# A change to a kernel

A Trainium2 kernel in Tile. Each change is traced through the code before it is run; then its result is given, and at the end why.

## The inputs

From the reference program:

~~~python
D_MODEL = 1024
BATCH = 1
SEQ = 512
DEPTH = 1
N_GROUPS = 4
GROUP_WIDTH = D_MODEL // N_GROUPS
HEAD_DIM = 64
GROUP_HEADS = GROUP_WIDTH // HEAD_DIM
CONV_CH = GROUP_WIDTH
CONV_WIDTH = 3
NSA_HEADS = GROUP_HEADS
CMP_LEN = 32
CMP_STRIDE = 16
SLC_LEN = 64
N_SLC = 16
WINDOW = 512
CMP_HIDDEN = GROUP_WIDTH
MLA_HEADS = GROUP_HEADS
Q_LORA = 3 * GROUP_WIDTH // 4
KV_LORA = GROUP_WIDTH // 2
NOPE_DIM = HEAD_DIM
ROPE_DIM = HEAD_DIM // 2
V_DIM = HEAD_DIM
ROPE_THETA = 10000.0
SB_HEADS = GROUP_HEADS
N_BUCKETS = 32
MAX_DISTANCE = 128
D_FF = 4 * D_MODEL
Q_BLOCK = 128
EPS = 1e-6
A_SIZES = [CONV_CH] * 3
NSA_SIZES = [NSA_HEADS * HEAD_DIM] + [HEAD_DIM] * 6 + [3 * NSA_HEADS]
MLA_SIZES = [Q_LORA, KV_LORA, ROPE_DIM]
SB_SIZES = [SB_HEADS * HEAD_DIM] * 3
IN_SIZES = A_SIZES + NSA_SIZES + MLA_SIZES + SB_SIZES
IN_COLS = sum(IN_SIZES)
f32 = jnp.float32
MEM_LEN = 256
HG_HEADS = 4
HG_KEY_DIM = 128
HG_VAL_DIM = 128
HG_KW = HG_HEADS * HG_KEY_DIM
HG_CHUNK = 64
def setup_inputs(seed=0):
    out = dict(first_inputs(seed))
    for name, value in second_inputs(seed + 1).items():
        if name != "x":
            out[name + "_2"] = value
    return out
def setup_inputs(seed=0):
    import zlib
    import numpy as np
    out = dict(_drawn_inputs(seed))
    spreads = {}
    factors = {'conv_b': 6.658,
     'nsa_q_norm': 8.0,
     'nsa_k_norm': 8.0,
     'mla_q_a_norm': 7.111,
     'mla_kv_norm': 5.164,
     'mla_q_norm': 7.855,
     'mla_k_norm': 7.165,
     'out_norm_w': 3.592,
     'norm2_w': 3.543,
     'norm_mix_2': 8.0,
     'lower_bounds_2': 8.0,
     'hg_norm_2': 8.0,
     'attn_sink_2': 8.0,
     'norm_mem_2': 8.0,
     'norm_mem_kv_2': 8.0,
     'norm_ffn_2': 20.468,
     'conv_b_2': 56.433,
     'final_norm_2': 8.039}
    for name, (base, spread) in spreads.items():
        noise = np.random.default_rng([zlib.crc32(name.encode()), seed]).standard_normal(out[name].shape)
        drawn = base * np.exp(spread * noise) if base else spread * noise
        out[name] = __import__('jax').numpy.asarray(drawn.astype(out[name].dtype))
    for name, factor in factors.items():
        out[name] = (out[name] * factor).astype(out[name].dtype)
    return out
~~~

## The kernel

This version passes the check below. Parts that the changes do not touch are left out, as marked.

~~~python
import math
from contextlib import ExitStack
import numpy as np
import concourse.bacc as bacc
import concourse.bass as bass
import concourse.tile as tile
from concourse import mybir
from concourse.bass_utils import run_bass_kernel_spmd
F32 = mybir.dt.float32
F32R = mybir.dt.float32r
U8 = mybir.dt.uint8
I32 = mybir.dt.int32
AF = mybir.ActivationFunctionType
OP = mybir.AluOpType
AX = mybir.AxisListType
PSUM = bass.MemoryType.PSUM
DRAM = bass.MemoryType.DRAM
P = 128
S = 512
D = 1024
NT = S // P
# ... lines 22 to 30 left out
def shape_constants():
    c = {}
    ident = np.eye(P, dtype=np.float32)
# ... lines 34 to 118 left out
class HL:
    def __init__(self, hi, lo):
        self.hi, self.lo = hi, lo
    def __getitem__(self, ix):
        return HL(self.hi[ix], self.lo[ix])
class Kern:
# ... lines 125 to 135 left out
    def T(self, pool, shape, dt, tag, bufs=None):
        self.n += 1
        if "mem" in self.dbgd or self.memlog is not None:
            sz = 4
            for d in shape[1:]:
                sz *= d
            self.memlog.setdefault(id(pool), {})[tag] = (sz, bufs)
        kw = {} if bufs is None else {"bufs": bufs}
        return pool.tile(list(shape), dt, name=f"{tag}_{self.n}", tag=tag, **kw)
# ... lines 145 to 147 left out
    def vec(self, name, p=P):
        o, n = VEC[name]
        return self.vecs[:p, o:o + n]
    def mm3(self, out, a, b, start=True, stop=True, skip=False):
        mm = self.nc.tensor.matmul
        mm(out, a.hi, b.hi, start=start, stop=False, skip_group_check=skip)
        mm(out, a.hi, b.lo, start=False, stop=False, skip_group_check=skip)
        mm(out, a.lo, b.hi, start=False, stop=stop, skip_group_check=skip)
    def split(self, hl, src, scale=None, lo_eng=None, hi_eng=None):
        nc = self.nc
        if scale is None:
            nc.scalar.activation(hl.hi, src, AF.Copy)
            (lo_eng or nc.vector).tensor_sub(hl.lo, src, hl.hi.bitcast(F32))
        else:
            nc.scalar.activation(hl.hi, src, AF.Copy, scale=scale)
            nc.vector.scalar_tensor_tensor(hl.lo, src, scale, hl.hi.bitcast(F32),
                                           op0=OP.mult, op1=OP.subtract)
    def hl(self, pool, shape, tag, bufs=None):
        return HL(self.T(pool, shape, F32R, tag + "h", bufs), self.T(pool, shape, F32R, tag + "l", bufs))
# ... lines 167 to 192 left out
    def wunit(self, w, r0, nk, segs):
# ... lines 194 to 199 left out
        raw, hi, lo = (self.T(self.wp, [P, 1024], dt, tg, bufs)[:, :nk * n].rearrange("p (k c) -> p k c", c=n)
# ... lines 201 to 223 left out
    def ps(self, tag):
        if tag == "mm":
            return self.T(self.mmp, [P, 512], F32, tag, 4)
        if tag not in self.tags:
            tag = self.spare
        return self.T(self.axp, [P, 512], F32, tag, self.tags[tag])
    def tproj_g(self, H, w, segs, evac, N=S, row_order=None, r0=0, nxt=None):
        KT = len(H)
# ... lines 232 to 236 left out
        for ui, u in enumerate(units):
            nk = min(2, KT - u)
# ... lines 239 to 251 left out
    def nproj_g(self, H, w, segs, evac, ntok=NT, nxt=None):
        KT = len(H)
# ... lines 254 to 257 left out
        for ui, u in enumerate(units):
            nk = min(2, KT - u)
# ... lines 260 to 326 left out
        self.split(nm.H[k], x, scale=nm.w[:, k:k + 1])
# ... lines 328 to 387 left out
    def setup(self):
        nc, tc, ctx, A = self.nc, self.tc, self.ctx, self.A
        self.cp = cp = ctx.enter_context(tc.tile_pool(name="cp", bufs=1))
        self.xp = ctx.enter_context(tc.tile_pool(name="xp", bufs=1))
        self.sp = ctx.enter_context(tc.tile_pool(name="sp", bufs=2))
        self.wp = ctx.enter_context(tc.tile_pool(name="wp", bufs=3))
        self.hp = ctx.enter_context(tc.tile_pool(name="hp", bufs=1))
# ... lines 395 to 400 left out
        self.ident = cm[:, 0:P]
# ... lines 402 to 460 left out
    def mixers1(self):
        nc, tc, A = self.nc, self.tc, self.A
        w = A["w_in"][0]
        self.phase(L=2, pT=1, o=1)
        with tc.tile_pool(name="xin", bufs=1) as xin:
# ... lines 466 to 478 left out
        with tc.tile_pool(name="mx", bufs=1) as mp:
            self.mp = mp
            self.yT = [None] * 8
            sqk = [None] * 4
# ... lines 483 to 488 left out
            qN = self.T(mp, [P, NT, 256], F32, "qN")
            svN = self.T(mp, [P, NT, 256], F32, "svN")
            def ev_qv(t, b):
                nc.scalar.activation(qN[:, t, :], b[:, :256], AF.Copy, scale=nm.rs[:, t:t + 1])
                nc.vector.tensor_scalar(svN[:, t, :], b[:, 256:512], nm.rs[:, t:t + 1], None, op0=OP.mult)
# ... lines 494 to 497 left out
            def side():
# ... lines 499 to 510 left out
                def ev_kv(t, b):
                    nc.scalar.activation(kvN[:, t, :], b, AF.Copy, scale=nm.rs[:, t:t + 1])
                yield from self.nproj_g(nm.H, w, [(1152, 268)], ev_kv, nxt=(w, 0, 2, [(1420, 352)]))
                self.nsa_norms(mp, qN, kvN)
            def side2():
                def ev_ncv(t, b):
                    nc.scalar.activation(ncv[:, t, :], b, AF.Copy, scale=nm.rs[:, t:t + 1])
# ... lines 518 to 522 left out
                self.group_out(ySB, 3, "pT")
# ... lines 524 to 529 left out
                for h in range(4):
                    hd.append(self.mla_head(h, st["mla"]))
# ... lines 532 to 535 left out
                for k in (6, 7, 0):
                    self.yH[k] = HL(self.T(mp, [P, S], F32R, "mla_p", 3), self.T(mp, [P, S], F32R, "mla_t", 3))
                self.yH[1] = self.hl(mp, [P, S], "cB", 1)
                for k in (6, 7, 0, 1):
                    self.operand(k, slice(0, S))
                yield from self.residual_g(self.yH, A["w_out"][0], row_order=[3, 0], nxt=(A["w_out"][0], 256, 2, [(0, 512)]))
            hd = []
            self.fq.append(side())
            heads = [self.sb_head(mp, h, sqk, svN, ySB) for h in range(4)]
# ... lines 545 to 564 left out
            n = self.nsa_prep(mp, qN, st["kvN"])
# ... lines 566 to 575 left out
            self.operand(2, slice(0, S))
            self.operand(3, slice(0, S))
            self.drain()
            self.group_out(yM, 2, "pT", direct=True)
# ... lines 580 to 582 left out
    def rotary_tables(self):
# ... lines 584 to 594 left out
        nc.vector.tensor_scalar(ni, ang, 1.0 / (2.0 * math.pi), None, op0=OP.mult)
# ... lines 596 to 598 left out
        for c in (c1, c2, c3):
            nc.vector.scalar_tensor_tensor(ang, nf, -c, ang, op0=OP.mult, op1=OP.add)
        for sgn in (1.0, -1.0):
            nc.vector.tensor_scalar(nf, ang, sgn, math.pi, op0=OP.mult, op1=OP.is_gt)
            nc.vector.scalar_tensor_tensor(ang, nf, -sgn * 2.0 * math.pi, ang, op0=OP.mult, op1=OP.add)
# ... lines 604 to 608 left out
        nc.vector.tensor_scalar(self.rS[:, :, 0:8], self.rS[:, :, 8:16], -1.0, None, op0=OP.mult)
        nc.vector.scalar_tensor_tensor(nf, ang, -1.0, ang, op0=OP.mult, op1=OP.max)
        nc.vector.tensor_scalar(nf, nf, -1.0, 0.5 * math.pi, op0=OP.mult, op1=OP.add)
        keep(nc.scalar.activation(self.rC[:, :, 8:16], nf, AF.Sin))
        nc.vector.tensor_copy(self.rC[:, :, 0:8], self.rC[:, :, 8:16])
    def group_stats(self, pool, yN, g, n=NT):
# ... lines 615 to 620 left out
        for t in range(n):
            nc.vector.tensor_scalar(yN[:, t, :], yN[:, t, :], rs[:, t:t + 1], None, op0=OP.mult)
    def group_out(self, yN, g, tag, direct=False, t0=0, t1=NT):
        nc = self.nc
        cols = slice(t0 * P, t1 * P)
        for c in range(2):
            b = self.ps(tag)
            for t in range(t1 - t0):
                nc.tensor.transpose(b[:, t * P:(t + 1) * P], yN[:, t, c * P:(c + 1) * P], self.ident)
# ... lines 630 to 632 left out
            else:
                if self.yT[k] is None:
                    self.yT[k] = self.T(self.mp, [P, S], F32, f"yT{k}")
                nc.scalar.activation(self.yT[k][:, cols], b[:, :(t1 - t0) * P], AF.Copy)
    def operand(self, k, cols, src=None):
        if self.yH[k] is None:
            self.yH[k] = self.hl(self.hp, [P, S], f"H{ {2: 6, 3: 7}.get(k, k)}", 1)
        self.split(self.yH[k][:, cols], self.yT[k][:, cols] if src is None else src,
                   scale=self.vec("on")[:, k:k + 1])
    def junk(self, pool):
        return self.T(pool, [P, 256], F32, "junk", 1)
    def attend(self, pool, logits, nk, v, o, s, tags=("sba", "sbe", "pT"), bound=None, done=None):
        nc = self.nc
        st = {}
        def first():
            L = logits()
            nm = self.T(pool, [P, 1], F32, tags[0] + "m", 6)
            nc.vector.tensor_reduce(nm, L[:, :nk], axis=AX.X, op=OP.max, negate=True)
# ... lines 651 to 653 left out
            nc.scalar.activation(p[:, :nk], L[:, :nk], AF.Exp, bias=nm, accum_out=s())
        def second():
            b = self.ps(tags[2])
            for t in range(nk // P):
                nc.tensor.transpose(b[:, t * P:(t + 1) * P], st["p"][:, t * P:(t + 1) * P], self.ident)
            pT = st["pT"] = self.T(pool, [P, 512], F32, tags[1], 3)
            self.evn += 1
            if self.evn % 2:
                nc.scalar.activation(pT[:, :nk], b[:, :nk], AF.Copy)
            else:
                nc.vector.tensor_copy(pT[:, :nk], b[:, :nk])
        def third():
            nt = nk // P
            for t in range(nt):
                nc.tensor.matmul(o(), st["pT"][:, t * P:(t + 1) * P], v(t), start=(t == 0), stop=(t == nt - 1))
            if done is not None:
                done()
        return first, second, third
    def trans_hl(self, pool, tiles, rows, scale, tag, bufs=1, ps="tr"):
        nc = self.nc
        b = self.ps(ps)
        for t, a in enumerate(tiles):
            nc.tensor.transpose(b[:rows, t * P:(t + 1) * P], a, self.ident)
        n = len(tiles) * P
# ... lines 678 to 683 stand in the diff
        hs = slice((h % 2) * 64, (h % 2) * 64 + 64)
        q, k = sqk[h // 2], sqk[2 + h // 2]
        bank = {0: 0, 1: 1, 2: 2, 3: 1}
        widths = [512, 512, 256]
        def R(kt, t, q0=None):
            o = 384 if kt == 3 else 0
            q0 = kt if q0 is None else q0
            return t[bank[kt]][:, o + (q0 - kt) * P: o + (NT - kt) * P]
# ... lines 692 to 695 left out
        def first():
            st["z"] = z = [self.ps('L'), self.ps('L'), self.ps('pT')]
            for kt in (0, 1, 3, 2):
                self.mm3(R(kt, z), k[hs, kt * P:(kt + 1) * P], q[hs, kt * P:S], start=(kt != 3), stop=True, skip=True)
            st["hi"], st["lo"] = [], []
            for i in range(3):
# ... lines 702 to 704 left out
                nc.scalar.activation(e, e, AF.Exp, scale=-1.0)
# ... lines 706 to 708 left out
                hl = self.hl(mp, [P, 512], "sbL", 3)
                self.split(hl[:, :n], e)
                st["hi"].append(hl.hi)
                st["lo"].append(hl.lo)
        def second():
            z = st["z"]
            for kt in range(NT):
                for m, j in [(self.trir, kt)] + [(self.negr, j) for j in range(kt + 1, NT)]:
                    for src in (st["hi"], st["lo"]):
                        nc.tensor.matmul(R(kt, z, j), m, R(j, src), start=False, stop=True, skip_group_check=True)
            st["a"] = []
            for i in range(3):
# ... lines 721 to 723 left out
                st["a"].append(a)
        def third():
# ... lines 726 to 730 left out
            nc.scalar.activation(ySB[:, :, h * 64:(h + 1) * 64], ov, AF.Copy)
        return first, second, third
    def conv(self, mp, nm, w):
        nc = self.nc
        v = [None] * 2
        def ev_cu(c, b):
# ... lines 737 to 744 left out
            cw = self.vec(f"cw{c}")
            y = self.yT[c] = self.T(self.mp, [P, S], F32, f"yT{c}", 1)
            nc.vector.tensor_scalar(y, v[c], cw[:, 2:3], self.vec("cb")[:, c:c + 1], op0=OP.mult, op1=OP.add)
            for sh in (1, 2):
                nc.vector.scalar_tensor_tensor(y[:, sh:], v[c][:, :S - sh], cw[:, 2 - sh:3 - sh], y[:, sh:],
                                               op0=OP.mult, op1=OP.add)
# ... lines 751 to 775 left out
    def nsa_norms(self, mp, qN, kvN):
        nc = self.nc
        ss = self.T(mp, [P, NT, 6], F32, "nss", 1)
        for t in (0, 2):
            sq = self.T(mp, [P, 2, 256], F32, "ev", 2)
            nc.scalar.activation(sq, qN[:, t:t + 2], AF.Square)
            nc.vector.tensor_reduce(ss[:, t:t + 2, 0:4], sq.rearrange("p t (h d) -> p t h d", d=64), axis=AX.X, op=OP.add)
        kview = kvN[:, :, 0:256].rearrange("p t (b c) -> p t b c", b=2)[:, :, :, 0:64]
        sqk = self.T(mp, [P, NT, 2, 64], F32, "ev", 2)
        nc.scalar.activation(sqk, kview, AF.Square)
        nc.vector.tensor_reduce(ss[:, :, 4:6], sqk, axis=AX.X, op=OP.add)
        rr = self.T(mp, [P, NT, 6], F32, "nrr", 1)
        self.rsqrt_mean(mp, rr, ss, 1.0 / 64, "nrr")
        for t in range(NT):
            qv = qN[:, t, :].rearrange("p (h d) -> p h d", d=64)
            nc.vector.tensor_mul(qv, qv, rr[:, t, 0:4].unsqueeze(2).to_broadcast([P, 4, 64]))
        for br in range(2):
            kb = kview[:, :, br, :]
            nc.vector.tensor_mul(kb, kb, rr[:, :, 4 + br:5 + br].to_broadcast([P, NT, 64]))
    def nsa_prep(self, mp, qN, kvN):
# ... lines 796 to 801 left out
        b = self.ps('pT')
# ... lines 803 to 810 left out
        TB = []
        for hp in range(2):
            Tf = self.T(mp, [P, 2, 256], F32, "sba", 3)
            nc.sync.dma_start(Tf, bass.AP(scr.tensor, scr.offset + hp * 2 * OHN + 1, [[1, P], [OHN, 2], [1, 256]]))
            tb = self.hl(mp, [P, 2, 256], "sbL", 3)
            self.split(tb, bass.AP(Tf.tensor, Tf.offset + 255, [Tf.ap[0], [256, 2], [-1, 256]]))
# ... lines 817 to 820 left out
                nc.gpsimd.tensor_copy(Tc[:, i, 2 * hp:2 * hp + 2, n0:n1 + 1],
                                      bass.AP(Tf.tensor, Tf.offset + 16 * (14 - s0),
                                              [Tf.ap[0], [256, 2], [-16, n1 - n0 + 1]]))
                if n0 > 0:
                    nc.gpsimd.memset(Tc[:, i, 2 * hp:2 * hp + 2, :n0], 0.0)
        kview = kvN[:, :, 0:256].rearrange("p t (b c) -> p t b c", b=2)[:, :, :, 0:64]
        wq = self.T(mp, [P, 1], F32, "wq8", 1)
        nc.vector.tensor_scalar(wq, self.vec("nsaq"), 0.125, None, op0=OP.mult)
# ... lines 829 to 835 stand in the diff
            nc.gpsimd.tensor_copy(kd[:, :, 0, :], kview[:, :, br, :])
            nc.gpsimd.tensor_copy(kd[:, :, 1, :], kview[:, :, br, :])
            self.fill(3)
            kT.append(self.trans_hl(mp, [kd[:, t].rearrange("p a d -> p (a d)") for t in range(NT)], P,
                                    self.vec(f"nsak{br + 1}"), f"sqk{2 + br}", ps="pT"))
        g = self.T(mp, [P, NT, 12], F32, "ng", 1)
        nc.scalar.activation(g, kvN[:, :, 256:268], AF.Exp, scale=-1.0)
        nc.vector.tensor_scalar(g, g, 1.0, None, op0=OP.add)
        nc.vector.reciprocal(g, g)
        gv = g.rearrange("p t (h b) -> p t b h", b=3)
        return qT, kT, gv, TB, Tc
    def nsa_units(self, mp, qts, kvN, prep, out):
        nc = self.nc
        qT, kT, gv, TB, Tc, kcT, vbd = prep
        units = []
        def nop():
            pass
        def tile_units(qt):
            qs = slice(qt * P, (qt + 1) * P)
            nk = (qt + 1) * P
# ... lines 856 to 863 stand in the diff
                nc.vector.tensor_reduce(mc, lc, axis=AX.X, op=OP.max)
                nc.vector.tensor_scalar(mc, mc, -1.0e20, None, op0=OP.max)
                nc.vector.tensor_sub(lc, lc, mc.unsqueeze(2).to_broadcast([P, 4, 32]))
                nc.scalar.activation(lc, lc, AF.Exp)
                sc = self.T(mp, [P, 4], F32, "nsc", 2)
                nc.vector.tensor_reduce(sc, lc, axis=AX.X, op=OP.add)
                nc.vector.tensor_scalar(sc, sc, 1.0e-30, None, op0=OP.max)
                nc.vector.reciprocal(sc, sc)
                nc.vector.tensor_mul(sc, sc, gv[:, qt, 0, :])
                nc.vector.tensor_mul(lc, lc, sc.unsqueeze(2).to_broadcast([P, 4, 32]))
            def c_second():
                b = self.ps('pT')
                nc.tensor.transpose(b[:, :P], st["lc"].rearrange("p h n -> p (h n)"), self.ident)
                pc = st["pc"] = self.T(mp, [P, P], F32, "npc", 1)
                nc.scalar.activation(pc, b[:, :P], AF.Copy)
            def c_third():
                oc = self.ps('pT')
                nc.tensor.matmul(oc[:, :256], st["pc"], vbd, start=True, stop=True)
                st["y"] = self.T(mp, [P, 1, 256], F32, "yq", 2)
                nc.scalar.activation(st["y"][:, 0, :], oc[:, :256], AF.Copy)
            def o(br, h):
                if "ov" not in st:
                    st["ov"] = self.ps('o').rearrange("p (b h d) -> p b h d", b=2, h=4)
                return st["ov"][:, br, h, :]
            def s(br, h):
                if "s" not in st:
# ... lines 890 to 898 stand in the diff
                    Lb, tb = L[:, nk - 256:nk], TB[h]
                nc.tensor.matmul(Lb, self.identr, tb.hi, start=False, stop=True, skip_group_check=True)
                nc.tensor.matmul(Lb, self.identr, tb.lo, start=False, stop=True, skip_group_check=True)
                return L
            def done():
                cf = self.T(mp, [P, 2, 4], F32, "ncf", 2)
                nc.vector.reciprocal(cf, st["s"])
                nc.vector.tensor_mul(cf, cf, gv[:, qt, 1:3, :])
# ... lines 907 to 909 left out
                for br in range(2):
                    nc.gpsimd.tensor_add(y, y, ob[:, br].rearrange("p h d -> p (h d)"))
                self.group_stats(mp, st["y"], 1, 1)
            group = (lambda: None, lambda: self.group_out(st["y"], 1, "pT", t0=qt, t1=qt + 1),
                     lambda: None)
            units.append((c_first, nop, nop))
            first = len(units)
            for br in range(2):
                for h in range(4):
                    vo = 64 + br * 128
                    units.append(self.attend(mp, lambda br=br, h=h: logits(br, h), nk,
                                             lambda t, vo=vo: kvN[:, t, vo:vo + 64], lambda br=br, h=h: o(br, h),
                                             lambda br=br, h=h: s(br, h), done=done if (br, h) == (1, 3) else None))
            units.insert(first + 4, (nop, c_second, c_third))
            return group
        for i, qt in enumerate(qts):
# ... lines 926 to 932 left out
    def compress_hidden(self, mp, AK, AV, out, nxt):
        nc, A = self.nc, self.A
        hid = self.ps('mm')
        for t, (src, off) in enumerate(((AK, 0), (AV, 1))):
            blk = self.T(mp, [P, 16, 32], F32, "ev", 2)
            nc.gpsimd.memset(blk[:, :, 31:32], 0.0)
            for half in range(2):
                v = src[:, 16 * half:16 * half + 496].rearrange("p (n l) -> p l n", l=16)
                v = v.rearrange("p (l two) n -> p l two n", two=2)[:, :, off, :]
                ps = self.vec(f"pos{t}")[:, 8 * half:8 * half + 8]
                nc.vector.tensor_add(blk[:, 8 * half:8 * half + 8, 0:31], v, ps.unsqueeze(2).to_broadcast([P, 8, 31]))
            B = self.hl(mp, [P, 16, 32], "cB", 1)
            self.split(B, blk)
            for u in range(4):
# ... lines 947 to 949 left out
                for k in range(4):
                    l = 4 * u + k
                    self.mm3(hid[:32, t * 256:(t + 1) * 256], B[:, l, :], W[:, k, :], start=(l == 0), stop=(l == 15))
# ... lines 953 to 955 left out
        nc.scalar.activation(e, hid[:32, :], AF.Copy)
        out["hid"] = e
    def compress_out(self, mp, out):
        nc, A = self.nc, self.A
        e = out["hid"]
        b = self.ps('L')
        for j in range(4):
            nc.tensor.transpose(b[:, j * 32:(j + 1) * 32], e[:, j * P:(j + 1) * P], self.ident[:32, :32])
        z = b[:, :P].rearrange("p (j n) -> p j n", n=32)
        hT = self.T(mp, [P, 4, 32], F32, "chT", 1)
        nc.scalar.activation(hT, z, AF.Exp, scale=-1.0)
# ... lines 967 to 972 left out
        kv = self.ps('L')
# ... lines 974 to 979 left out
        ss = self.T(mp, [32, 1], F32, "css", 1)
        nc.scalar.activation(sq, kv[:32, :64], AF.Square, accum_out=ss)
        rs = self.T(mp, [32, 1], F32, "crs", 1)
        self.rsqrt_mean(mp, rs, ss, 1.0 / 64, "crs")
        for a in range(2):
            nc.vector.tensor_scalar(kn[:, a * 64:(a + 1) * 64], kv[:32, :64], rs, None, op0=OP.mult)
        yield
        vn = self.T(mp, [32, 64], F32, "cvn", 1)
# ... lines 988 to 999 stand in the diff
            nc.sync.dma_start(vbd[h * 32:h * 32 + 31, h * 64:(h + 1) * 64], vn[:31, :])
        out["comp"] = kcT, vbd
        yield
    def mla_stats(self, mp, ncv):
        nc = self.nc
        ss = self.T(mp, [P, NT, 2], F32, "mss", 1)
        for t in range(NT):
            nc.scalar.activation(self.junk(mp)[:, :192], ncv[:, t, :192], AF.Square, accum_out=ss[:, t, 0:1])
            nc.scalar.activation(self.junk(mp)[:, :128], ncv[:, t, 192:320], AF.Square, accum_out=ss[:, t, 1:2])
        nc.vector.tensor_scalar(ss[:, :, 0:1], ss[:, :, 0:1], 128.0 / 192.0, None, op0=OP.mult)
        rr = self.T(mp, [P, NT, 2], F32, "mrr", 1)
        self.rsqrt_mean(mp, rr, ss, 1.0 / 128, "mrr")
        for t in range(NT):
            nc.vector.tensor_scalar(ncv[:, t, 0:192], ncv[:, t, 0:192], rr[:, t, 0:1], None, op0=OP.mult)
            nc.vector.tensor_scalar(ncv[:, t, 192:320], ncv[:, t, 192:320], rr[:, t, 1:2], None, op0=OP.mult)
    def mla_trans(self, mp, ncv):
        nc = self.nc
        r = []
        for c0, n, wn in ((0, P, "qa0"), (P, 64, "qa1"), (192, P, "kva")):
            b = self.ps("mm")
            for t in range(NT):
                nc.tensor.transpose(b[:n, t * P:(t + 1) * P], ncv[:, t, c0:c0 + n], self.ident)
            hl = HL(self.T(mp, [P, S], F32R, "mla_p", 3), self.T(mp, [P, S], F32R, "mla_t", 3))
            self.split(hl[:n], b[:n, :], scale=self.vec(wn, n))
            r.append(hl[:n])
        return r
    def mla_proj(self, mp, ncv, cq, out):
        nc, A = self.nc, self.A
        qN = [self.T(self.xp, [P, 4, 96], F32, f"x{t}") for t in range(NT)]
        kN = [self.T(self.xp, [P, 4, 96], F32, f"x{NT + t}") for t in range(NT)]
        vN = self.T(mp, [P, NT, 4, 64], F32, "yN", 2)
        def ev_q(t, b):
            nc.scalar.activation(qN[t].rearrange("p h d -> p (h d)"), b, AF.Copy)
        def ev_kv(t, b):
            bv = b.rearrange("p (h d) -> p h d", d=P)
            nc.scalar.activation(kN[t][:, :, 0:64], bv[:, :, 0:64], AF.Copy)
# ... lines 1036 to 1038 left out
        wq = self.T(mp, [P, 1], F32, "mwq", 1)
        nc.vector.tensor_scalar(wq, self.vec("mq"), 96.0 ** -0.5, None, op0=OP.mult)
        out["mla"] = qN, kN, vN, wq
    def mla_rope(self, mp, ncv, m):
        nc = self.nc
        qN, kN, vN, wq = m
# ... lines 1045 to 1051 left out
        for t in range(NT):
            rope(qN[t][:, :, 64:96], t, 4)
# ... lines 1054 to 1057 left out
        for a, x in enumerate((qN, kN)):
# ... lines 1059 to 1064 left out
        for a, x in enumerate((qN, kN)):
            for t in range(NT):
                nc.vector.tensor_mul(x[t], x[t], rr2[:, a, t].unsqueeze(2).to_broadcast([P, 4, 96]))
    def mla_head(self, h, prep):
        qN, kN, vN, wq = prep
        qT = self.trans_hl(self.hp, [qN[t][:, h, :] for t in range(NT)], 96, wq[:96], f"H{2 * h}", ps="mm")
        kT = self.trans_hl(self.hp, [kN[t][:, h, :] for t in range(NT)], 96, self.vec("mk", 96), f"H{2 * h + 1}", ps="mm")
        return qT, kT
    def mla_units(self, mp, hd, prep, yN):
        nc = self.nc
        units = []
        def head(h):
            st = {}
            def logits(qt):
                nk = (qt + 1) * P
                qT, kT = hd[h]
                L = self.ps("L")
                self.mm3(L[:, :nk], qT[:96, qt * P:nk], kT[:96, 0:nk])
                nc.tensor.matmul(L[:, nk - P:nk], self.identr, self.causr, start=False, stop=True, skip_group_check=True)
                return L
# ... lines 1085 to 1097 left out
            for qt in range(NT):
                units.append(self.attend(mp, lambda qt=qt: logits(qt), (qt + 1) * P, lambda t: prep["mla"][2][:, t, h, :],
                                         lambda qt=qt: o(qt), lambda qt=qt: s(qt), ("sba", "sbe", "pT"),
# ... lines 1101 to 1104 left out
    def ffn1(self):
# ... lines 1106 to 1109 left out
        with tc.tile_pool(name="ffn1", bufs=1) as fp:
            for half in range(2):
                h = [None] * 16
                for gq in range(4):
                    def ev(c, b):
                        j = 4 * gq + c
                        r = self.T(self.sp, [P, S], F32, "nsq", 2)
                        nc.vector.scalar_tensor_tensor(r, b, 0.0, nm.R, op0=OP.max, op1=OP.mult)
                        nc.scalar.activation(r, r, AF.Square)
                        h[j] = self.hl(fp, [P, S], f"h{j}")
                        self.split(h[j], r)
# ... lines 1121 to 1127 left out
    def mixers2(self):
# ... lines 1129 to 1131 left out
        with tc.tile_pool(name="b2", bufs=1) as bp:
            self.phase(lv=2, tr=1, o=1)
            v = self.T(bp, [P, NT, 512], F32, "v8")
            def ev_v(t, b):
                nc.scalar.activation(v[:, t, :], b, AF.Copy, scale=nm.rs[:, t:t + 1])
# ... lines 1137 to 1140 left out
            qkv = self.T(bp, [P, NT, 768], F32, "qkv")
            with tc.tile_pool(name="gla", bufs=1) as gp:
# ... lines 1143 to 1146 left out
                def ev_g(t, b):
                    z = self.T(gp, [P, S], F32, "ev", 2)
                    nc.scalar.activation(z, b, AF.Copy, scale=nm.rs[:, t:t + 1])
                    nc.scalar.activation(g[:, t, :], z, AF.Sigmoid)
                    nc.gpsimd.tensor_mul(g[:, t, :], g[:, t, :], z)
                def ev_qkv(o, n):
                    def f(t, b):
                        nc.scalar.activation(qkv[:, t, o:o + n], b, AF.Copy, scale=nm.rs[:, t:t + 1])
# ... lines 1155 to 1176 left out
                self.fq.append(side())
                for h in range(4):
                    while st["n"] <= h:
                        self.fill(1)
                    for lv, _ in enumerate(self.gla_head(gp, h, st, v)):
# ... lines 1182 to 1195 left out
            self.phase(L=2, o=1, pT=1)
            with tc.tile_pool(name="win", bufs=1) as wp:
                oN, units = self.window(wp, qkv)
# ... lines 1199 to 1216 left out
                self.fq.append(side())
# ... lines 1218 to 1222 left out
                attT = [self.trans_hl(bp, [oN[:, t, c * P:(c + 1) * P] for t in range(NT)], P, None, f"rT{c}", ps="pT")
# ... lines 1224 to 1228 left out
                for half in range(2):
                    def ev_att(c, b):
# ... lines 1231 to 1234 left out
                        mH[k] = self.hl(self.hp, [P, S], f"H{k}", 1)
                        self.split(mH[k], M[k])
# ... lines 1237 to 1240 left out
    def gla_proj(self, gp, h, nm, w, lb, out, nxt):
# ... lines 1242 to 1247 left out
        def ev(c, b):
            z = self.T(gp, [P, S], F32, "ev", 2)
            nc.vector.tensor_mul(z, b, nm.R)
            if c == 0:
                nc.scalar.activation(qh, z, AF.Sigmoid)
                nc.vector.scalar_tensor_tensor(qh, z, 128.0 ** -0.5, qh, op0=OP.mult, op1=OP.mult)
            else:
# ... lines 1255 to 1258 left out
                nc.vector.tensor_scalar(f, z, om[:, h:h + 1], l[:, h:h + 1], op0=OP.mult, op1=OP.add)
                nc.vector.tensor_scalar(Y[:, dr, :], f, -1.0, 1.0, op0=OP.mult, op1=OP.add)
                nc.gpsimd.tensor_mul(X[:, 1 - dr, :], qh, f)
        yield from self.tproj_g(nm.H, w, [(h * P, P), (512 + h * P, P), (1024 + h * P, P)], ev, nxt=nxt)
    def gla_head(self, gp, h, st, v):
        nc = self.nc
        qh, X, Y, Tt = st[h]
        ks = self.T(gp, [P, S], F32, "gym", 2)
        nc.gpsimd.tensor_add(ks, Y[:, 0, :], Y[:, 1, :])
        Am = self.T(gp, [P, NT, S], F32, "gA", 1)
        b = self.ps('lv')
        for t in range(NT):
            ts_ = slice(t * P, (t + 1) * P)
            nc.tensor.matmul(b[:, ts_], ks[:, ts_], qh[:, ts_], start=True, stop=True)
        Av = bass.AP(Am.tensor, Am.offset, [Am.ap[0], [S + P, NT], [1, P]])
        nc.scalar.activation(Av, b.rearrange("p (t j) -> p t j", t=NT), AF.Copy)
# ... lines 1275 to 1279 left out
        while c < S:
            if c < P:
                b = self.ps('lv')
                ym = self.T(gp, [P, S], F32, "gym", 2)
                nc.scalar.activation(ym.rearrange("p (n a i) -> p n a i", a=2, i=c), mix(Y, c), AF.Copy)
# ... lines 1285 to 1289 left out
            elif c == P:
# ... lines 1291 to 1296 left out
                for t in range(NT):
                    u = t ^ 1
                    nc.scalar.activation(Am[:, t, u * P:(u + 1) * P], b[:, t * P:(t + 1) * P], AF.Copy)
            else:
                for d in range(2):
# ... lines 1302 to 1307 left out
                    nc.scalar.activation(Am[:, 2 * d:2 * d + 2, u:u + 256], b.rearrange("p (j n) -> p j n", j=2), AF.Copy)
# ... lines 1309 to 1331 left out
        nc.scalar.activation(oN, ov, AF.Copy)
# ... lines 1333 to 1339 left out
    def gla_out(self, bp, h, st, g, recT):
# ... lines 1341 to 1343 left out
        for t in range(NT):
            nc.vector.scalar_tensor_tensor(oN[:, t, :], oN[:, t, :], rs[:, t:t + 1], g[:, t, h * P:(h + 1) * P],
                                           op0=OP.mult, op1=OP.mult)
            nc.tensor.transpose(bt[:, t * P:(t + 1) * P], oN[:, t, :], self.ident)
        recT[h] = self.hl(bp, [P, S], f"rT{h}")
        self.split(recT[h], bt, scale=self.vec("hg")[:, h:h + 1])
    def window(self, wp, qkv):
        nc, A = self.nc, self.A
        snk = self.T(wp, [P, 8], F32, "snk")
        nc.sync.dma_start(snk, bass.AP(A["attn_sink_2"].tensor, A["attn_sink_2"].offset, [[0, P], [1, 8]]))
        nsnk = self.T(wp, [P, 8], F32, "nsnk")
        nc.vector.tensor_scalar(nsnk, snk, -1.0, None, op0=OP.mult)
        for t in range(NT):
            x = qkv[:, t, 0:640].rearrange("p (h d) -> p h d", d=64)
            u = self.T(wp, [P, 10, 16], F32, "wu", 2)
            for a in range(2):
                nc.vector.tensor_mul(u[:, :, 8 * a:8 * a + 8], x[:, :, 8 - 8 * a:16 - 8 * a],
                                     self.rS[:, t, 8 * a:8 * a + 8].unsqueeze(1).to_broadcast([P, 10, 8]))
            nc.vector.tensor_mul(x[:, :, 0:16], x[:, :, 0:16], self.rC[:, t, :].unsqueeze(1).to_broadcast([P, 10, 16]))
# ... lines 1363 to 1369 stand in the diff
            for a in range(2):
                nc.gpsimd.tensor_copy(kd[:, :, a, :], qkv[:, :, 512 + kh * 64:576 + kh * 64])
            kT.append(self.trans_hl(wp, [kd[:, t].rearrange("p a d -> p (a d)") for t in range(NT)], P, None, f"wk{kh}", ps="pT"))
        oN = self.T(wp, [P, NT, 512], F32, "oN")
        units = []
        def tile_units(i):
            k0, k1 = max(0, i - 1), min(NT, i + 2)
# ... lines 1377 to 1386 stand in the diff
                    nc.tensor.matmul(L[:, nk - P:nk], self.identr, self.causr, start=False, stop=True, skip_group_check=True)
                return L
            def bound(h, m):
                if "s" not in st:
                    st["s"] = self.T(wp, [P, 8], F32, "wsum", 2)
                    st["nm"] = self.T(wp, [P, 8], F32, "wnm", 2)
                nc.vector.tensor_scalar(st["nm"][:, h:h + 1], m, nsnk[:, h:h + 1], None, op0=OP.min)
                return st["nm"][:, h:h + 1]
# ... lines 1395 to 1398 left out
            def done():
                s = st["s"]
                es = self.T(wp, [P, 8], F32, "wes", 2)
# ... lines 1402 to 1407 left out
            for h in range(8):
                kh = h // 4
                units.append(self.attend(wp, lambda h=h: logits(h), nk,
                                         lambda t, kh=kh: qkv[:, k0 + t, 640 + kh * 64:704 + kh * 64],
                                         lambda h=h: o(h), lambda h=h: st["s"][:, h:h + 1], ("wp", "wpT", "pT"),
# ... lines 1413 to 1416 left out
    def memory(self):
        nc, tc, A = self.nc, self.tc, self.A
        self.phase(L=2, pt=1, o=1)
        wq, wkv, wo = A["w_mem_q_2"][0], A["w_mem_kv_2"][0], A["w_mem_o_2"][0]
        K, Q, O = [None] * 8, [None] * 8, [None] * 8
        with tc.tile_pool(name="mem", bufs=1) as kp:
            V = HL(self.T(kp, [P, 2, D], F32R, "Vh"), self.T(kp, [P, 2, D], F32R, "Vl"))
            mn = Kern.Norm()
            def prep():
                cols = []
                for c in range(4):
                    r = self.T(kp, [P, 2, 256], F32, f"mcol{c}", 1)
                    nc.sync.dma_start(r, A["mem_2"][0, :, c * 256:(c + 1) * 256].rearrange("(t p) c -> p t c", p=P))
                    cols.append(r)
                mn.N, mn.w, mn.k = 256, self.vec("nmkv"), 0
# ... lines 1432 to 1434 left out
                for k in range(8):
                    b = self.ps("L")
                    for t in range(2):
                        nc.tensor.transpose(b[:, t * P:(t + 1) * P], cols[k // 2][:, t, (k % 2) * P:(k % 2 + 1) * P],
                                            self.ident)
# ... lines 1440 to 1446 left out
            def proj_k(half, nxt):
                def ev_k(c, b):
# ... lines 1449 to 1451 left out
                    K[k] = self.hl(kp, [P, 256], f"K{k}")
                    self.split(K[k], t[:, :256])
                yield from self.tproj_g(mn.H, wkv, [(half * 512, 512)], ev_k, N=256, nxt=nxt)
            def proj_v(half, nxt):
                def ev_v(t, b):
                    self.split(V[:, t, half * 512:(half + 1) * 512], b, scale=mn.rs[:, t:t + 1])
                yield from self.nproj_g(mn.H, wkv, [(1024 + half * 512, 512)], ev_v, ntok=2, nxt=nxt)
            def proj_q(half, nxt):
                def ev_q(c, b):
                    k = 4 * half + c
                    t = self.T(self.sp, [P, S], F32, "nsq", 2)
                    nc.vector.scalar_tensor_tensor(t, b, 0.0625, nm.R, op0=OP.mult, op1=OP.mult)
                    Q[k] = self.hl(kp, [P, S], f"Q{k}")
                    self.split(Q[k], t)
                yield from self.tproj_g(nm.H, wq, [(half * 512, 512)], ev_q, nxt=nxt)
            def unit(h, qh):
                st = {}
                def first():
                    L = self.ps("L")
                    for i in range(2):
                        q0 = (2 * qh + i) * P
                        for d in range(2):
                            self.mm3(L[:, i * 256:(i + 1) * 256], Q[2 * h + d][:, q0:q0 + P], K[2 * h + d],
                                     start=(d == 0), stop=(d == 1), skip=True)
                    Lv = L.rearrange("p (i n) -> p i n", i=2)
# ... lines 1477 to 1484 left out
                def second():
                    b = self.ps("pt").rearrange("p (j q) -> p j q", j=2)
                    for j in range(2):
                        for i in range(2):
                            nc.tensor.transpose(b[:, j, i * P:(i + 1) * P], st["p"][:, i, j * P:(j + 1) * P], self.ident)
                    st["pT"] = self.hl(kp, [P, 2, 256], "mpT", 2)
                    self.split(st["pT"], b)
                def third():
                    o = self.ps("o").rearrange("p (d q) -> p d q", d=2)
                    for d in range(2):
                        c0 = h * 256 + d * P
                        for j in range(2):
                            self.mm3(o[:, d], V[:, j, c0:c0 + P], st["pT"][:, j], start=(j == 0), stop=(j == 1), skip=True)
                    for d in range(2):
                        k = 2 * h + d
                        if O[k] is None:
                            O[k] = self.hl(self.hp, [P, S], f"H{k}", 1)
                        self.split(O[k][:, qh * 256:(qh + 1) * 256], o[:, d])
                return first, second, third
            nm = self.nm4 = self.norm_begin(self.hp, "nmem")
            self.fq.append(prep())
            for i, _ in enumerate(self.residual_g(self.mix, A["w_mix_out_2"][0], "x3", nm, nxt=(wkv, 0, 2, [(0, 512)]),
# ... lines 1507 to 1512 left out
            uk, uq = (wkv, 0, 2, [(512, 512)]), (wq, 0, 2, [(512, 512)])
            uv = [(wkv, 0, 2, [(1024 + i * 512, 512)]) for i in range(2)]
            uo = [(wo, i * 512, 2, [(0, 512)]) for i in range(2)]
            for g in (proj_k(0, (wq, 0, 2, [(0, 512)])), proj_q(0, uq), proj_q(1, uv[0]), proj_v(0, uk)):
# ... lines 1517 to 1521 left out
            self.fq.append(self.residual_g(O[:4], wo, nxt=uo[1]))
# ... lines 1523 to 1526 left out
    def ffn2(self):
# ... lines 1528 to 1530 left out
        dw = [self.vec(f"dw{t}") for t in range(3)]
        db = self.vec("db")
        self.phase(o=4)
        with tc.tile_pool(name="ffn2", bufs=1) as fp:
            acc = self.T(self.sp, [P, S], F32, "nacc", 1)
            xw = [None] * 8
            for j0, nj in ((0, 12), (12, 10)):
                h = [None] * nj
                for jj in range(0, nj, 2):
                    us = [None, None]
                    def ev(c, b):
# ... lines 1542 to 1550 left out
                        nc.vector.tensor_scalar(y, z, dw[1][:, j:j + 1], db[:, j:j + 1], op0=OP.mult, op1=OP.add)
                        nc.vector.scalar_tensor_tensor(y[:, 1:], z[:, :S - 1], dw[0][:, j:j + 1], y[:, 1:],
                                                       op0=OP.mult, op1=OP.add)
                        nc.vector.scalar_tensor_tensor(y[:, :S - 1], z[:, 1:], dw[2][:, j:j + 1], y[:, :S - 1],
                                                       op0=OP.mult, op1=OP.add)
                        nc.scalar.activation(z, y, AF.Silu)
                        nc.gpsimd.tensor_mul(z, z, us[c])
                        h[jj + c] = self.hl(fp, [P, S], f"h{jj + c}")
                        self.split(h[jj + c], z)
                    o = (j0 + jj) * P
                    self.tproj(nm.H, A["w_up_2"][0], [(o, 256), (F + o, 256)], ev)
                def final(k):
# ... lines 1563 to 1568 left out
                    nc.vector.tensor_scalar(self.x[k], self.x[k], self.vec("nfin")[:, k:k + 1], None, op0=OP.mult)
                def turn(half):
                    r = [self.ps("o") for _ in range(NT)]
                    for c in range(4):
                        for t in range(NT):
                            nc.tensor.transpose(r[t][:, c * P:(c + 1) * P], self.x[half * 4 + c][:, t * P:(t + 1) * P],
                                                self.ident)
# ... lines 1576 to 1611 left out
~~~

## The check

Each version is built for the chip and then run in the instruction-level simulator with its race detector on. The run must end, and the outputs must be finite and agree with the reference within bounds. A version can fail by a data race, a semaphore race, a deadlock, NaN or inf, wrong values, a read of memory that it has not written, or a refusal by the build. The simulator fills memory that was never written with NaN and refuses most reads of bytes that still belong to an earlier tile. Tile gives a tile its slot at its first write; tiles of one tag take their slots in the order in which the code first writes them, while other ready work may be reordered; a deadlock over slots is found when the kernel is built. The race detector takes semaphore waits and drains, with what follows from them, as order. Queue order serves between TensorE's matmuls and transposes, except in the row-tile case below; on another engine it does not order a compute instruction's write after an earlier compute instruction's read, whatever the distance. It also counts as data races, when nothing orders them, two engines on one PSUM bank and 32-partition quadrant, reads included; two matmuls from different row tiles of one tiling mode into one bank and quadrant; and two Pool instructions in which different Q7 cores both read or both write the same 16 partitions, the cores being counted from each operand's start partition. A wait on an engine's compute instruction covers its earlier compute instructions. Most reads of SBUF or PSUM bytes last written under another tensor's name are refused, padding included.

## Change 1, to the kernel above

~~~diff
--- before.py
+++ after.py
@@ -678,6 +678,24 @@
         hl = self.hl(pool, [P, n], tag, bufs)
         self.split(hl[:rows], b[:rows, :n], scale=scale)
         return hl
+    def trans_pair(self, pool, tiles, scale, tag, ps="pT"):
+        nc = self.nc
+        b = self.ps(ps)
+        for t, a in enumerate(tiles):
+            nc.tensor.transpose(b[:, t * P:(t + 1) * P], a, self.ident)
+        r = []
+        for i, s in enumerate("hl"):
+            x = self.T(pool, [P, S], F32R, tag + s, 1)
+            own, oth = slice(i * 64, i * 64 + 64), slice(64 - i * 64, 128 - i * 64)
+            nc.scalar.activation(x[own], b[own], AF.Copy, scale=scale[own])
+            nc.vector.scalar_tensor_tensor(x[oth], b[own], scale[own], x[own].bitcast(F32),
+                                           op0=OP.mult, op1=OP.subtract)
+            r.append(x)
+        return r
+    def mm_pair(self, out, h, q, qs, k, ks):
+        hs = slice((h % 2) * 64, (h % 2) * 64 + 64)
+        self.nc.tensor.matmul(out, q[h][:, qs], k.hi[:, ks], start=True, stop=False)
+        self.nc.tensor.matmul(out, q[h][hs, qs], k.lo[hs, ks], start=False, stop=True)
     def sb_head(self, mp, h, sqk, svN, ySB):
         nc = self.nc
         st = {}
@@ -829,7 +847,7 @@
         qT = []
         for c in range(2):
             self.fill(1)
-            qT.append(self.trans_hl(mp, [qN[:, t, c * P:(c + 1) * P] for t in range(NT)], P, wq, f"sqk{c}", ps="pT"))
+            qT += self.trans_pair(mp, [qN[:, t, c * P:(c + 1) * P] for t in range(NT)], wq, f"sqk{c}")
         kT = []
         for br in range(2):
             kd = self.T(mp, [P, NT, 2, 64], F32, "ev", 2)
@@ -856,8 +874,10 @@
             st = {}
             def c_first():
                 Lc = self.ps('L')
-                for c in range(2):
-                    self.mm3(Lc[:, c * 64:(c + 1) * 64], qT[c][:, qs], kcT)
+                for h in range(4):
+                    Lh = Lc[:, h * 32:(h + 1) * 32]
+                    nc.tensor.matmul(Lh, qT[h][:, qs], kcT.hi, start=True, stop=False)
+                    nc.tensor.matmul(Lh, qT[h][:, qs], kcT.lo[:, h % 2], start=False, stop=True)
                 lc = st["lc"] = self.T(mp, [P, 4, 32], F32, "nlc", 1)
                 nc.vector.tensor_add(lc, Lc[:, :P].rearrange("p (h n) -> p h n", n=32), Tc[:, qt])
                 mc = self.T(mp, [P, 4], F32, "nmc", 2)
@@ -890,9 +910,8 @@
                     st["s"] = self.T(mp, [P, 2, 4], F32, "nsum", 2)
                 return st["s"][:, br, h:h + 1]
             def logits(br, h):
-                hs = slice((h % 2) * 64, (h % 2) * 64 + 64)
                 L = self.ps('L')
-                self.mm3(L[:, :nk], qT[h // 2][hs, qs], kT[br][hs, 0:nk])
+                self.mm_pair(L[:, :nk], h, qT, qs, kT[br], slice(0, nk))
                 if qt == 0:
                     Lb, tb = L[:, 0:P], TB[h][:, P:256]
                 else:
@@ -988,12 +1007,13 @@
         nc.vector.tensor_copy(vn, kv[:32, 64:P])
         b2 = self.ps('L')
         nc.tensor.transpose(b2[:, :32], kn, self.ident[:32, :32])
-        kcT = self.hl(mp, [P, 64], "ckT", 1)
-        nc.vector.memset(kcT.hi.bitcast(F32), 0.0)
+        kcT = HL(self.T(mp, [P, 32], F32R, "ckTh", 1), self.T(mp, [P, 2, 32], F32R, "ckTl", 1))
         nc.vector.memset(kcT.lo.bitcast(F32), 0.0)
+        nc.scalar.activation(kcT.hi, b2[:, :32], AF.Copy, scale=self.vec("nsak0"))
         for a in range(2):
             rw = slice(a * 64, (a + 1) * 64)
-            self.split(kcT[rw, a * 32:(a + 1) * 32], b2[rw, :32], scale=self.vec("nsak0")[rw])
+            nc.vector.scalar_tensor_tensor(kcT.lo[rw, a], b2[rw, :32], self.vec("nsak0")[rw],
+                                           kcT.hi[rw].bitcast(F32), op0=OP.mult, op1=OP.subtract)
         vbd = self.T(mp, [P, 256], F32, "vbd", 1)
         nc.gpsimd.memset(vbd, 0.0)
         for h in range(4):
@@ -1363,7 +1383,9 @@
             nc.vector.tensor_add(x[:, :, 0:16], x[:, :, 0:16], u)
         eighth = self.T(wp, [P, 1], F32, "w8")
         nc.vector.memset(eighth, 0.125)
-        qT = [self.trans_hl(wp, [qkv[:, t, c * P:(c + 1) * P] for t in range(NT)], P, eighth, f"wq{c}", ps="pT") for c in range(4)]
+        qT = []
+        for c in range(4):
+            qT += self.trans_pair(wp, [qkv[:, t, c * P:(c + 1) * P] for t in range(NT)], eighth, f"wq{c}")
         kT = []
         for kh in range(2):
             kd = self.T(wp, [P, NT, 2, 64], F32, "wkd", 1)
@@ -1377,10 +1399,8 @@
             nk = (k1 - k0) * P
             st = {}
             def logits(h):
-                c, kh = h // 2, h // 4
-                hs = slice((h % 2) * 64, (h % 2) * 64 + 64)
                 L = self.ps('L')
-                self.mm3(L[:, :nk], qT[c][hs, i * P:(i + 1) * P], kT[kh][hs, k0 * P:k1 * P])
+                self.mm_pair(L[:, :nk], h, qT, slice(i * P, (i + 1) * P), kT[h // 4], slice(k0 * P, k1 * P))
                 if i > 0:
                     nc.tensor.matmul(L[:, 0:P], self.identr, self.causupr, start=False, stop=True, skip_group_check=True)
                 if i < NT - 1:
~~~

### Trace

1. Hunks in order.
- `trans_pair` (new): transposes into `b = self.ps("pT")`; two F32R tiles `[P, S]`, tags `tag+"h"` and `tag+"l"`; ScalarE writes `x[own]`, VectorE writes `x[oth]`.
- `mm_pair` (new): a 128-row matmul with `start=True`, then a 64-row matmul on rows `hs` with `start=False, stop=True`, into one `out`.
- `nsa_prep`: `qT` becomes four tiles, tags `sqk0h, sqk0l, sqk1h, sqk1l`.
- `c_first`: eight matmuls into `Lc[:, h*32:(h+1)*32]` replace six.
- NSA `logits`: `mm3` becomes `mm_pair`.
- `compress_out`: `kcT.hi` is `[P, 32]`, `kcT.lo` is `[P, 2, 32]`; the memset of hi goes.
- `window`: `qT` becomes eight tiles, tags `wq0h` to `wq3l`.
- window `logits`: `mm_pair` with `kT[h // 4]`.

2. Layout from `trans_pair`. `b` holds head 2c on partitions 0-63 and head 2c+1 on 64-127, in 4 × 128 = 512 columns.
- i=0, tag h: `own` = 0:64, `oth` = 64:128. `x[0:64]` = rounded `scale*b[0:64]`, `x[64:128]` = remainder of the even head.
- i=1, tag l: `own` = 64:128, `oth` = slice(0, 64). `x[64:128]` = hi of the odd head, `x[0:64]` = its lo.
- Every byte of `x` gets written: 128 partitions by `S` = 512 columns, and both callers pass `NT` = 4 tiles, so all of `b` is written first.
- List order: c=0 gives `qT[0], qT[1]`; c=1 gives `qT[2], qT[3]`; in `window` c=3 gives `qT[6], qT[7]`. The index is the head.

3. Is the VectorE instruction legal? It reads `b[own]` from PSUM (one PSUM tensor input), `scale[own]` as an SBUF pointer scalar and `x[own]` from SBUF, all from partition 0 (i=0) or 64 (i=1). The Trainium skill, "VectorE: DVE Perf Modes", says the compiler back end compares the start partitions of the SBUF inputs, pointer scalar included; those agree. The hang rule needs two SBUF tensor inputs in different quadrants, and there is one. The output starts 64 partitions away. The same page's model tracks input and output start quadrants separately, which presumes they may differ, but it does not state this 64-partition case outright. That remains a refusal risk. In and out halves of `x` are disjoint, so no partial overlap arises.

4. PSUM access on `b`. For i=0, VectorE reads `x[own]`, which ScalarE wrote, so it follows ScalarE's read of quadrants 0-1. ScalarE's i=1 read covers quadrants 2-3 and may overlap VectorE's i=0 read of quadrants 0-1: different quadrants, and Tile serialises two engines on one bank within a tensor besides. VectorE's i=1 read follows ScalarE's through `x[own]`. No collision.

5. Arithmetic of `mm_pair`. `kd[:, :, 0, :]` and `kd[:, :, 1, :]` both copy the key, so `k.hi` holds the same key on both partition halves (in `window`, `for a in range(2)` does this). The NSA scale `nsak{br+1}` must be equal on both halves; odd heads already read rows 64:128 of `kT[br]` under it.
- h=0: matmul 1 = rows 0-63 qhi·khi + rows 64-127 qlo·khi; matmul 2, `hs` = 0:64, qhi·klo.
- h=3: tile `sqk1l`; rows 0-63 qlo·khi, rows 64-127 qhi·khi; `hs` = 64:128 holds hi, giving qhi·klo.
- window h=5: `qT[5]` is c=2, i=1, `kT[1]`, `hs` = 64:128.
These are the three terms of `mm3`. `wq` and `eighth` are `[P, 1]` and are sliced by `own`, the same rows that the old split scaled. The sums match.

6. Row tiles in one bank. `mm_pair` writes one `L` bank with a 128-row matmul, then a 64-row one at row 0 or 64, then the 128-row `identr` matmuls. The check counts matmuls from different row tiles of one tiling mode. Each `logits` call takes a fresh `L = self.ps('L')` and issues exactly one 64-row matmul into it, so no two 64-row tiles meet in one tensor. The full-row neighbours share array rows with it and belong to another mode; queue order serves there. Slot reuse: `L=2`, and a reused slot that held a head's tile first passes through VectorE's `tensor_reduce` and ScalarE's `Exp` on the old tile before release. The rule is not met.

7. Written bits and groups in `mm_pair`. `start=True` on matmul 1 clears the bank and writes `L[:, :nk]` on all 128 partitions; matmul 2 covers the same region and adds. For qt=0, nk=128; qt=3, nk=512, one bank. Window i=0: nk=256; i=1: 384; i=3: 256. The group opens and closes inside `mm_pair`, so no skip flag is needed; the later bias matmuls carry `skip_group_check=True` and find bits set.

8. `c_first`. h=0 writes columns 0:32, h=1 32:64, h=3 96:128. Does `start=True` of h=1 damage h=0? The Trainium skill, "PSUM — Partial Sum Buffer", says the first-matmul flag clears the bank's bits and leaves data. h=0's group is closed by then, matmuls complete in program order, and nothing accumulates on it later. All eight are 128-row, which keeps a single row tile in `Lc`.
- `kn[:, a*64:(a+1)*64]` duplicates the key, so `b2[:, :32]` has it on both halves.
- h=0: `kcT.lo[:, 0]` is klo on rows 0-63, zero on 64-127; q rows 0-63 are hi.
- h=1: `kcT.lo[:, 1]` is klo on rows 64-127, where q is hi.
The column order (h n) equals the old block-diagonal order c*64 + a*32. The read `Lc[:, :P]` covers only written columns.

9. Writers of `kcT`. The activation writes all of `kcT.hi` (128 × 32), so the removed memset leaves no gap. `kcT.lo` is zeroed whole, then `[0:64, 0]` and `[64:128, 1]` are overwritten; Tile tracks that write-after-write. The inputs `nsak0[rw]` and `kcT.hi[rw]` start at the same partition. VectorE's reads of `b2` follow ScalarE's through `kcT.hi`. `b2` partitions 0-127, columns 0:32 all come from the transpose of `kn`, 32 × 128.

10. Slots and space. Tags `sqk0h` to `sqk1l` and `wq*h/l` keep `[P, 512]`, one buffer, and the order h then l. One dependency shifts: tag l is now first written by ScalarE instead of VectorE, and tag h by both. Both wait for release by earlier readers of `sqk[h // 2]` in `sb_head`, which read hi and lo together in `mm3`, so they free at the same point. The lines that sequence `sb_head` against `nsa_prep` are left out. `ckTh` shrinks from 256 to 128 bytes, `ckTl` stays at 256. No growth, no new cycle in the printed lines.

11. F32R operands. Each matmul pairs two F32R operands; `x` is written as F32R by activation and `scalar_tensor_tensor`, the two writers `split` uses, and read back through `.bitcast(F32)`. The moving operand `kcT.lo[:, h % 2]` is a contiguous `[128, 32]` run. The operands of matmul 2 both start at `hs`, which matches the row tile position.

12. Weighing. No fault is certain on any schedule. Possible ones, by order met: a build refusal of the partition-shifted VectorE write `x[oth]`; then a race report for the 128-row and 64-row matmuls sharing `L`. The second is the riskiest new access, closed by the two belonging to different tiling modes (step 6); `L = self.ps('L')` gives each unit its own tile with a single 64-row matmul, and `c_first` uses zero-padded 128-row matmuls. The values reproduce the three terms of `mm3`. The version is expected to pass.

Verdict before the run: it passes the check (chance of passing: 80 in 100).

### Result

The version passed the check.

## Why change 1 passed

A near version failed with a data race:

~~~text
PsumBankConflict: PSUM bank conflict (core 0): PE WRITE(L_313_1498) and the earlier PE WRITE(L_313_1498) both use PSUM bank 5, partitions 0-31, and nothing orders them: the earlier instruction is PE instruction #693 and engine PE is only synchronized with PE instructions through #676. PSUM collision: two Tensor Engine matmuls from different row tiles (stationary operands at SBUF partitions 0 and 64, tiling mode 64x128) write the same PSUM bank quadrant (partitions 0-127 and 0-127) without ordering. The PE array runs different row tiles of one tiling mode concurrently; on trn2 this is NRT error 1004 (PSUM_COLLISION) at 4 or more fp32 columns per matmul and silently wrong sums at 1-2 columns.
[cut]
~~~

From that version to this one:

~~~diff
--- before.py
+++ after.py
@@ -876,5 +876,7 @@
                 Lc = self.ps('L')
                 for h in range(4):
-                    self.mm_pair(Lc[:, h * 32:(h + 1) * 32], h, qT, qs, kcT, slice(0, 32))
+                    Lh = Lc[:, h * 32:(h + 1) * 32]
+                    nc.tensor.matmul(Lh, qT[h][:, qs], kcT.hi, start=True, stop=False)
+                    nc.tensor.matmul(Lh, qT[h][:, qs], kcT.lo[:, h % 2], start=False, stop=True)
                 lc = st["lc"] = self.T(mp, [P, 4, 32], F32, "nlc", 1)
                 nc.vector.tensor_add(lc, Lc[:, :P].rearrange("p (h n) -> p h n", n=32), Tc[:, qt])
@@ -1006,6 +1008,11 @@
         b2 = self.ps('L')
         nc.tensor.transpose(b2[:, :32], kn, self.ident[:32, :32])
-        kcT = self.hl(mp, [P, 32], "ckT", 1)
-        self.split(kcT, b2[:, :32], scale=self.vec("nsak0"))
+        kcT = HL(self.T(mp, [P, 32], F32R, "ckTh", 1), self.T(mp, [P, 2, 32], F32R, "ckTl", 1))
+        nc.vector.memset(kcT.lo.bitcast(F32), 0.0)
+        nc.scalar.activation(kcT.hi, b2[:, :32], AF.Copy, scale=self.vec("nsak0"))
+        for a in range(2):
+            rw = slice(a * 64, (a + 1) * 64)
+            nc.vector.scalar_tensor_tensor(kcT.lo[rw, a], b2[rw, :32], self.vec("nsak0")[rw],
+                                           kcT.hi[rw].bitcast(F32), op0=OP.mult, op1=OP.subtract)
         vbd = self.T(mp, [P, 256], F32, "vbd", 1)
         nc.gpsimd.memset(vbd, 0.0)
~~~

The weakest place is `c_first`, where all four heads write one PSUM tile, `Lc`, at columns `h * 32:(h + 1) * 32`. The rule comes from the check and from the Trainium skill, "PSUM — Partial Sum Buffer": matmuls from different row tiles of one tiling mode may not write one bank and quadrant unordered. The message agrees.

The near version called `self.mm_pair` there. Its second matmul takes `q[h][hs, qs]`, 64 rows starting at partition 0 for even h and 64 for odd h. That put 64-row tiles at both offsets into `Lc`. The message names this: one tensor `L_313_1498`, bank 5, stationary operands at partitions 0 and 64, mode 64x128. The pair is likely h=0 and h=1; the message does not name heads.

This version issues `nc.tensor.matmul(Lh, qT[h][:, qs], kcT.lo[:, h % 2], ...)` on all 128 rows, so `Lc` sees a single row tile. `nc.vector.memset(kcT.lo.bitcast(F32), 0.0)` leaves zeros on the half where `qT[h]` holds lo, so the added term is still qhi·klo.

`mm_pair` also stands in the passing kernel, in both `logits`. There `L = self.ps('L')` gives each head its own tile with one 64-row matmul. Whether a 128-row and a 64-row matmul may share a bank on the chip is not run.

The trace in hindsight. Steps 6 and 8 decided it: one 64-row matmul per fresh `L`, and eight 128-row matmuls into `Lc`, the place where the near version raced. The result settles two doubts for this check: the build accepts the VectorE write `x[oth]` 64 partitions from its inputs (step 3), and the detector accepts `mm_pair` inside `logits` (step 6); neither is run on the chip. Resting on left-out lines: equal halves of `nsak{br+1}` and `nsak0` (steps 5, 8), the shape of `kn` (step 9), and the release of the `sqk` tags (step 10).

To carry over. When a change adds matmuls on 64-row slices of the stationary operand, list per PSUM tile the start partition of each such matmul; slices at 0 and at 64, in one tiling mode, into one bank and quadrant collide when nothing orders them. Check above all a loop that writes several heads into column ranges of a single tile.
